# A change to a kernel

A Trainium2 kernel in raw Bass. Each change is traced through the code before it is run; then its result is given, and at the end why.

## The inputs

From the reference program:

~~~python
D_MODEL = 1024
BATCH = 1
SEQ = 256
DEPTH = 2
CHUNK = 64
N_MIXERS = 2
N_ATTN_LAYERS = (DEPTH + 1) // 2
N_HGRN_LAYERS = DEPTH // 2
A_HEADS = 8
A_HEAD_DIM = D_MODEL // (2 * A_HEADS)
A_QK_WIDTH = A_HEADS * 2 * A_HEAD_DIM
A_V_WIDTH = A_HEADS * 2 * A_HEAD_DIM
Q_BLOCK = 128
ROT_DIM = A_HEAD_DIM // 4
ROPE_THETA = 500000.0
H_EXPAND = 128
H_HEADS = D_MODEL // H_EXPAND
H_WIDTH = H_HEADS * H_EXPAND
H_VDIM = H_WIDTH // H_HEADS
N_EXPERTS = 64
N_GROUPS = 8
TOPK_GROUP = 4
TOP_K = 8
EXPERT_FF = D_MODEL // 4
ROUTED_SCALE = 2.5
MOE_BLOCK = 256
ALPHA = (2 * DEPTH) ** 0.25
BETA = (8 * DEPTH) ** -0.25
LN_EPS = 1e-5
kernel_name = "hybrid_diffattn_hgrn2_moe_deepnorm"
_drawn_inputs = setup_inputs
def setup_inputs(seed: int = 0) -> dict:
    key = jax.random.key(seed)
    ks = jax.random.split(key, 24)
    def nrm(k, shape, scale):
        return jax.random.normal(k, shape, jnp.float32) * scale
    x = nrm(ks[0], (BATCH, SEQ, D_MODEL), 1.0)
    attn_w_in = jnp.concatenate([
        nrm(ks[1], (N_ATTN_LAYERS, D_MODEL, 2 * A_QK_WIDTH), D_MODEL ** -0.5),
        nrm(ks[2], (N_ATTN_LAYERS, D_MODEL, A_V_WIDTH), BETA * D_MODEL ** -0.5)], axis=-1)
    attn_w_out = nrm(ks[3], (N_ATTN_LAYERS, A_V_WIDTH, D_MODEL), BETA * A_V_WIDTH ** -0.5)
    attn_lambda = nrm(ks[4], (N_ATTN_LAYERS, 4, A_HEAD_DIM), 0.1)
    attn_subln = 1.0 + nrm(ks[5], (N_ATTN_LAYERS, 2 * A_HEAD_DIM), 0.02)
    hgrn_w_in = jnp.concatenate([
        nrm(ks[6], (N_HGRN_LAYERS, D_MODEL, 2 * H_WIDTH), D_MODEL ** -0.5),
        nrm(ks[7], (N_HGRN_LAYERS, D_MODEL, H_WIDTH), BETA * D_MODEL ** -0.5),
        nrm(ks[8], (N_HGRN_LAYERS, D_MODEL, H_WIDTH), D_MODEL ** -0.5)], axis=-1)
    hgrn_w_out = nrm(ks[9], (N_HGRN_LAYERS, H_WIDTH, D_MODEL), BETA * H_WIDTH ** -0.5)
    hgrn_lower_bounds = nrm(ks[10], (DEPTH, H_WIDTH), 0.1)
    hgrn_norm = 1.0 + nrm(ks[11], (N_HGRN_LAYERS, H_VDIM), 0.02)
    moe_router = nrm(ks[12], (DEPTH, D_MODEL, N_EXPERTS), D_MODEL ** -0.5)
    moe_router_bias = nrm(ks[13], (DEPTH, N_EXPERTS), 0.01)
    moe_w_gate_up = nrm(ks[14], (DEPTH, N_EXPERTS, D_MODEL, 2 * EXPERT_FF), D_MODEL ** -0.5)
    moe_w_down = nrm(ks[15], (DEPTH, N_EXPERTS, EXPERT_FF, D_MODEL), BETA * EXPERT_FF ** -0.5)
    shared_w_gate_up = nrm(ks[16], (DEPTH, D_MODEL, 2 * EXPERT_FF), D_MODEL ** -0.5)
    shared_w_down = nrm(ks[17], (DEPTH, EXPERT_FF, D_MODEL), BETA * EXPERT_FF ** -0.5)
    ln_gain = 1.0 + nrm(ks[18], (DEPTH, 2, D_MODEL), 0.02)
    ln_bias = nrm(ks[19], (DEPTH, 2, D_MODEL), 0.02)
    return {"x": x, "attn_w_in": attn_w_in, "attn_w_out": attn_w_out, "attn_lambda": attn_lambda,
            "attn_subln": attn_subln, "hgrn_w_in": hgrn_w_in, "hgrn_w_out": hgrn_w_out,
            "hgrn_lower_bounds": hgrn_lower_bounds, "hgrn_norm": hgrn_norm, "moe_router": moe_router,
            "moe_router_bias": moe_router_bias, "moe_w_gate_up": moe_w_gate_up, "moe_w_down": moe_w_down,
            "shared_w_gate_up": shared_w_gate_up, "shared_w_down": shared_w_down,
            "ln_gain": ln_gain, "ln_bias": ln_bias}
def setup_inputs(seed=0):
    import zlib
    import numpy as np
    out = dict(_drawn_inputs(seed))
    spreads = {}
    factors = {'hgrn_lower_bounds': 5.786, 'hgrn_norm': 3.801}
    for name, (base, spread) in spreads.items():
        noise = np.random.default_rng([zlib.crc32(name.encode()), seed]).standard_normal(out[name].shape)
        drawn = base * np.exp(spread * noise) if base else spread * noise
        out[name] = jnp.asarray(drawn.astype(out[name].dtype))
    for name, factor in factors.items():
        out[name] = (out[name] * factor).astype(out[name].dtype)
    return out
~~~

## The kernel

This version passes the check below. Parts that the changes do not touch are left out, as marked.

~~~python
import math
from contextlib import ExitStack
import numpy as np
import concourse.bass as bass
from concourse import mybir
ALU = mybir.AluOpType
ACT = mybir.ActivationFunctionType
AX = mybir.AxisListType.X
F32 = mybir.dt.float32
F32R = mybir.dt.float32r
I32 = mybir.dt.int32
P = 128
SEQ, D = 256, 1024
TT = SEQ // P
J = D // P
DEPTH = 2
CHUNK = 64
BANK = 512
HALVES = D // BANK
HEADS = 8
SUB = 64
ROT = SUB // 4
RH = ROT // 2
ROPE_THETA = 500000.0
NE, NG, TOPG, TOPK = 64, 8, 4, 8
GE = NE // NG
FF = D // 4
FT = FF // P
SLOTS = 64
PAIRS = NE // 2
RESIDUAL_AT = 8
SHARED_AT = 20
BLOCKS = SEQ // SLOTS
EXTRA = NE * (BLOCKS - 1)
OVF = SEQ * TOPK // SLOTS
ROUTED_SCALE = 2.5
ALPHA = (2 * DEPTH) ** 0.25
EPS = 1e-5
BIG = 3.0e38
FORGET_MIN = 1e-19
LEVELS = [128, 64, 32, 16, 8, 4, 2, 1]
NO_SLOT = 999.0
LAMBDA_INIT = 0.8 - 0.6 * math.exp(-0.3 * 0)
CONST_WIDTHS = dict(ident=P, before=P, ones=P, cos=TT * RH, sin=TT * RH, amask=P + SEQ,
# ... lines 45 to 49 left out
CONSTS = _at
COMPACT = [m for m in LEVELS if m < 32] + [0]
def constants():
    c = np.zeros((P, CONSTS), np.float32)
    def put(name, value):
        a, b = CONST_AT[name]
        c[:, a:b] = value
# ... lines 57 to 82 left out
ITEMS = []
for _layer, _chunks in ((0, 6), (1, 8)):
    ITEMS += [("in", _layer, c) for c in range(_chunks)]
    ITEMS += [("out", _layer, c) for c in range(HALVES)]
    if _layer == 1:
        ITEMS.append(("ln", _layer, 0))
    ITEMS += [("sgu", _layer, 0), ("sdn", _layer, 0), ("ln", _layer, 1)]
ITEM = {item: k for k, item in enumerate(ITEMS)}
ATTN_COLUMNS = [0, 1024, 2048, 512, 1536, 2560]
HGRN_COLUMNS = [2048, 1024, 1536, 0, 512, 2560, 3072, 3584]
TURN_BANK = [4, 5, 4, 5, 0, 1, 2, 3]
def unit_bank(n):
    return n % 4 if n < 4 or n >= 12 else 6 + n % 2
def level_bank(i):
    return [4, 6, 4, 5, 6, 7, 4, 5, 6][i]
def build_trunk(nc, x_in, attn_w_in, attn_w_out, attn_lambda, attn_subln, hgrn_w_in, hgrn_w_out,
# ... lines 99 to 101 left out
    def sb(name, shape, dt=F32):
        return ctx.enter_context(nc.sbuf_tensor(name, shape, dt))
    def sem(name):
        return ctx.enter_context(nc.semaphore(name))
    with ctx:
# ... lines 107 to 118 left out
        alpha_hi, alpha_lo = sb("alpha_hi", [P, P], F32R), sb("alpha_lo", [P, P], F32R)
        y_hi = sb("y_hi", [P, HALVES, BANK], F32R)
        y_lo = sb("y_lo", [P, HALVES, BANK], F32R)
        work = sb("work", [P, 6144])
        w_router = sb("w_router", [P, J, NE])
# ... lines 124 to 126 left out
        ps = ctx.enter_context(nc.psum_tensor("ps", [P, 8, BANK], F32))
        def const(name, width=None):
            a, b = CONST_AT[name]
            return cst[:, a:b]
        ident = const("ident")
        GU, DN = J * 2 * FF, FT * D
        def gate_up_of(slot):
            w = w_gu[:, slot, :] if slot < 2 else odd[:, (slot - 2) * GU:(slot - 1) * GU]
            return w
        def down_of(slot):
            return w_dn[:, slot, :] if slot < 2 else odd[:, 2 * GU + (slot - 2) * DN:2 * GU + (slot - 1) * DN]
        def part(tensor, at, *shape):
            v = tensor[:, at:at + int(np.prod(shape))]
            names = "abcd"[:len(shape)]
            return v.rearrange(f"p ({' '.join(names)}) -> p {' '.join(names)}", **dict(zip(names, shape))) if len(shape) > 1 else v
# ... lines 142 to 173 left out
        ovf_cols = small[:, 68:70]
        stats = part(small, 203, TT, HALVES, 6)
        mean_var = part(small, 227, TT, 2)
        rstd, eps_var = part(small, 231, TT), part(small, 233, TT)
# ... lines 178 to 218 left out
        logit_ps, score_ok, chosen_ok, pos_ps, route_ok = sem("logit_ps"), sem("score_ok"), sem("chosen_ok"), sem("pos_ps"), sem("route_ok")
        ovf_cols_ok, ovf_row_ps, ovf_ok = sem("ovf_cols_ok"), sem("ovf_row_ps"), sem("ovf_ok")
        sh_ps, sh_silu, sh_hid, shT_ps, shT_ev = sem("sh_ps"), sem("sh_silu"), sem("sh_hid"), sem("shT_ps"), sem("shT_ev")
        pick_ok, xg_ps, xg_ev, gu_ps = sem("pick_ok"), sem("xg_ps"), sem("xg_ev"), sem("gu_ps")
        silu_ok, hid_ok, hidT_ps, hidT_ev = sem("silu_ok"), sem("hid_ok"), sem("hidT_ps"), sem("hidT_ev")
        dn_ps, yhi_ok, ylo_ok, moe_ps = sem("dn_ps"), sem("yhi_ok"), sem("ylo_ok"), sem("moe_ps")
        sdn_ps = sem("sdn_ps")
        mask_ok, alpha_ok = sem("mask_ok"), sem("alpha_ok")
        scores_clear, sq_ok = sem("scores_clear"), sem("sq_ok")
        dve_chain, act_chain = sem("dve_chain"), sem("act_chain")
        OV = [{n: sem(f"o{layer}_{n}") for n in ("gu_in", "dn_in", "pick", "xps", "xev", "gups", "silu", "hid", "tps", "tev", "dps", "yhi", "ylo", "done")}
              for layer in range(DEPTH)]
        block = ctx.enter_context(nc.Block())
        def rows(w):
            return w.rearrange("(p j) n -> p j n", j=J)
        def expert_gu(layer, e):
            w = moe_w_gate_up[layer]
            w = w[e] if isinstance(e, int) else w[bass.ds(e, 1)].rearrange("a d n -> (a d) n")
            return w.rearrange("(p j) n -> p (j n)", j=J)
        def expert_dn(layer, e):
            w = moe_w_down[layer]
            w = w[e] if isinstance(e, int) else w[bass.ds(e, 1)].rearrange("a d n -> (a d) n")
            return w.rearrange("(p j) n -> p (j n)", j=FT)
        def last_use(k):
            name, layer, c = ITEMS[k]
            return {"in": (proj_ps, 12 * layer + 2 * c + 2), "out": (outp_ps, 4 * layer + 2 * c + 2),
                    "ln": (x_ready, 4 * layer + 2 * c + 2), "sgu": (sh_ps, TT * (layer + 1)), "sdn": (sdn_ps, layer + 1)}[name]
        @block.sync
        def _(sp):
            def load_item(k):
# ... lines 249 to 252 left out
                if name == "in":
                    w, col = (attn_w_in, ATTN_COLUMNS[c]) if layer == 0 else (hgrn_w_in, HGRN_COLUMNS[c])
                    dst, src = buf.rearrange("p (j n) -> p j n", j=J), rows(w[0])[:, :, col:col + BANK]
                elif name == "out":
                    w = attn_w_out if layer == 0 else hgrn_w_out
                    dst = buf.rearrange("p (h n) -> p h n", h=HEADS)
                    src = w[0].rearrange("(h p) n -> p h n", p=P)[:, :, c * BANK:(c + 1) * BANK]
                elif name == "ln":
                    for i, v in enumerate((ln_gain, ln_bias)):
                        sp.dma_start(buf[:, i * D:(i + 1) * D], v[layer, c:c + 1, :].broadcast_to([P, D])).then_inc(stream_in[k % 2], 16)
                    return
                elif name == "sgu":
                    dst, src = buf, shared_w_gate_up[layer].rearrange("(p j) n -> p (j n)", j=J)
                else:
                    dst, src = buf[:, 0:DN], shared_w_down[layer].rearrange("(p j) n -> p (j n)", j=FT)
                sp.dma_start(dst, src).then_inc(stream_in[k % 2], 16)
            def load_pair(layer, p, e, u, parts=(0, 1), down_parts=(0, 1)):
                g = layer * PAIRS + p
                if not isinstance(g, int) or g >= 2:
                    sp.wait_ge(gu_ps, g - 1)
                for i in parts:
                    sp.dma_start(gate_up_of(2 * u + i), expert_gu(layer, e + i)).then_inc(gu_in[2 * u + i], 16)
                if not isinstance(g, int) or g >= 2:
                    sp.wait_ge(dn_ps, 2 * g - 2)
                for i in down_parts:
                    sp.dma_start(down_of(2 * u + i), expert_dn(layer, e + i)).then_inc(dn_in[2 * u + i], 16)
# ... lines 279 to 308 left out
            for layer in range(DEPTH):
# ... lines 310 to 337 left out
                s = OV[layer]
                sp.wait_ge(ovf_ok, layer + 1)
                n = sp.value_load(ovf_list[0:1, 0:1], min_val=0, max_val=OVF - 1)
                with sp.If(n > 0):
# ... lines 342 to 357 left out
        def _(pe):
            def item(name, layer, c):
                k = ITEM[name, layer, c]
                n = sum(2 if ITEMS[i][0] == "ln" else 1 for i in range(k % 2, k + 1, 2))
                pe.wait_ge(stream_in[k % 2], 16 * n)
                return stream[:, k % 2, :]
            def turn_x(b, tt):
                if b == 0:
                    pe.wait_ge(x_loaded[tt], 16)
                else:
                    pe.wait_ge(x_ready, 2 * (b - 1) + tt + 1)
                for j in range(J):
                    t = pe.transpose(ps[:, 2 * tt + j // 4, (j % 4) * P:(j % 4 + 1) * P],
                                     x[:, tt, j:D:J], ident)
                t.then_inc(xT_ps, 1)
            def xT_wait(b, tt):
                pe.wait_ge(xT_act, 2 * b + tt + 1)
                if b == 0 or tt == 1:
                    pe.wait_ge(xT_dve, b + tt + 1)
            def rows_unit(w, tt, n, js=range(J)):
                if n >= 4 and js[0] == 0:
                    pe.wait_ge(proj_ev, n - 3 if n >= 12 else max(n - 1, 4))
                for j in js:
                    t = pe.matmul(ps[:, unit_bank(n), :], xT[:, j, tt * P:(tt + 1) * P], w[:, j, :],
                                  start=(j == 0), stop=(j == J - 1))
                if js[-1] == J - 1:
                    t.then_inc(proj_ps, 1)
            def columns_unit(w, half, n):
                pe.wait_ge(proj_ev, n - 3)
                for i in range(2):
                    for j in range(J):
                        c = (2 * half + i) * P
                        t = pe.matmul(ps[:, n % 4, i * SEQ:(i + 1) * SEQ], w[:, j, c:c + P], xT[:, j, :],
                                      start=(j == 0), stop=(j == J - 1))
                t.then_inc(proj_ps, 1)
                return t
            def turn_heads(o, tt, hh, bank):
                for i in range(4):
                    h = 4 * hh + i
                    t = pe.transpose(ps[:, bank, i * P:(i + 1) * P], o[:, tt, h * P:(h + 1) * P], ident)
                t.then_inc(oT_ps, 1)
            def out_unit(layer, c, tt, heads):
                w = item("out", layer, c).rearrange("p (h n) -> p h n", h=HEADS)
                for h in heads:
                    t = pe.matmul(ps[:, tt * HALVES + c, :], oT[:, h, tt * P:(tt + 1) * P], w[:, h, :],
                                  start=(h == 0), stop=(h == HEADS - 1))
                if heads[-1] == HEADS - 1:
                    t.then_inc(outp_ps, 1)
# ... lines 406 to 414 left out
            def unit(n):
                rows_unit(item("in", 0, n // 2).rearrange("p (j n) -> p j n", j=J), n % 2, n)
# ... lines 417 to 429 left out
            def scores(h):
# ... lines 431 to 438 left out
                for m in range(2):
                    rows_m = slice(m * SUB, (m + 1) * SUB)
                    b = 2 * (h % 2) + m
                    pe.matmul(ps[:, b, 0:P + SEQ], ident_r, mask_r, start=True, stop=False, skip_group_check=True)
                    pe.matmul(ps[:, b, 0:P], a_qT[rows_m, h, 0:P], a_kT[rows_m, h, 0:P], start=False, stop=True,
                              skip_group_check=True)
                    t = pe.matmul(ps[:, b, P:P + SEQ], a_qT[rows_m, h, P:SEQ], a_kT[rows_m, h, :],
                                  start=False, stop=True, skip_group_check=True)
                t.then_inc(sc_ps, 1)
            def turn_diff(h):
                pe.wait_ge(diff_ok, h + 1)
                if h:
                    pe.wait_ge(dT_ev, h)
                for i in range(3):
                    t = pe.transpose(ps[:, 4, i * P:(i + 1) * P], diff[:, h % 2, i * P:(i + 1) * P], ident)
                t.then_inc(dT_ps, 1)
            def values(h):
                pe.wait_ge(dT_ev, h + 1)
                pe.wait_ge(proj_ev, 6 if h < 4 else 12)
                if h >= 2:
                    pe.wait_ge(o_ev, h - 1)
                v, dT, a = v_tok[:, :, h * P:(h + 1) * P], diffT[:, h % 2, :], SEQ * (h % 2)
                pe.matmul(ps[:, 5, a:a + P], dT[:, 0:P], v[:, 0, :], start=True, stop=True)
                pe.matmul(ps[:, 5, a + P:a + SEQ], dT[:, P:2 * P], v[:, 0, :], start=True, stop=False)
                pe.matmul(ps[:, 5, a + P:a + SEQ], dT[:, 2 * P:3 * P], v[:, 1, :], start=False, stop=True)\
                  .then_inc(pv_ps, 1)
            pe.wait_ge(vec_in, 64)
# ... lines 466 to 515 left out
            for tt in range(TT):
                turn_heads(a_o, tt, 1, 6 + tt)
            for c in range(HALVES):
                for tt in range(TT):
                    pe.wait_ge(oT_ev, 3 + tt)
                    out_unit(0, c, tt, range(4, HEADS))
            def gather(g, r, bank=4):
                if r == 0:
                    pe.wait_ge(pick_ok, g + 2)
                if bank == 4:
                    pe.wait_ge(xg_ev, 3 * g + r)
                for i in range(2):
                    j = 2 * r + i
                    for n, (tt, half) in enumerate([(tt, half) for tt in range(TT) for half in (x_hi, x_lo)]):
                        t = pe.matmul(ps[:, bank, i * 2 * P:(i + 1) * 2 * P].rearrange("p (u c) -> p u c", u=2),
                                      half[:, tt, j, :], pick[:, :, tt, :], start=(n == 0), stop=(n == 3))
                t.then_inc(xg_ps, 1)
            def turn_pick(g, u, gates, bank=4):
                if not isinstance(g, int) or g % PAIRS:
                    pe.wait_ge(xg_ev, 3 * g + (4, 2)[u])
                for tt in range(TT):
                    pe.transpose(ps[:, bank, tt * P:(tt + 1) * P], pick[:, u, tt, :].bitcast(F32), ident)
                for tt in range(TT):
                    t = pe.matmul(ps[:, bank, SEQ:SEQ + 2], pick[:, u, tt, :].bitcast(F32), gates(tt),
                                  start=(tt == 0), stop=(tt == TT - 1))
                t.then_inc(xg_ps, 1)
            def gate_up(g, u, turn, weights=gate_up_of, rounds=False, last=False):
                if not rounds:
                    pe.wait_ge(xg_ev, 3 * g + (4, 1)[u])
                for i in range(2):
                    pe.wait_ge(gu_in[2 * u + i], turn)
                for j in range(J):
                    if last and j == J // 2:
                        for i in range(2):
                            pe.wait_ge(tail_gu_in[i], 16 * (g // PAIRS + 1))
                    if rounds and j % 2 == 0:
                        pe.wait_ge(xg_ev, 3 * g + j // 2 + 1)
                    for i in range(2):
                        a, b = i * SLOTS, (i + 1) * SLOTS
                        t = pe.matmul(ps[a:b, 5, :], xg[:, u, j, a:b],
                                      weights(2 * u + i)[:, j * BANK:(j + 1) * BANK],
                                      start=(j == 0), stop=(j == J - 1))
                t.then_inc(gu_ps, 1)
            def turn_hidden(g, u, layer, first):
                pe.wait_ge(hid_ok, g + 1)
                if first:
                    pe.wait_ge(shT_ev, TT * layer + 1)
                for f in range(FT):
                    t = pe.transpose(ps[:, 6, f * P:(f + 1) * P], hid[:, u, f:FF:FT], ident)
                t.then_inc(hidT_ps, 1)
            def down(g, u, half, turn, last=False):
                if half == 0:
                    pe.wait_ge(hidT_ev, g + 1)
                    for i in range(2):
                        pe.wait_ge(dn_in[2 * u + i], turn)
                elif last:
                    for i in range(2):
                        pe.wait_ge(tail_dn_in[i], 16 * (g // PAIRS + 1))
                for f in range(FT):
                    for i in range(2):
                        a, b = i * SLOTS, (i + 1) * SLOTS
                        at = f * D + half * BANK
                        t = pe.matmul(ps[a:b, 5 + 2 * half, :], hidT[:, u, f, a:b],
                                      down_of(2 * u + i)[:, at:at + BANK], start=(f == 0), stop=(f == FT - 1))
                t.then_inc(dn_ps, 1)
            def scatter(g, u, half, first=False, last=False):
                pe.wait_ge(ylo_ok, 2 * g + half + 1)
                if half == 0:
                    pe.wait_ge(xg_ev, 3 * g + (5, 3)[u])
                for tt in range(TT):
                    for y in (y_hi, y_lo):
                        pe.matmul(ps[:, tt * HALVES + half, :], place[:, u, tt * P:(tt + 1) * P], y[:, half, :],
                                  start=first and y is y_hi, stop=last and y is y_lo, skip_group_check=True)
            def experts(layer):
                pe.wait_ge(router_in, 16 * (layer + 1))
# ... lines 591 to 597 left out
                def shared_gate_up(tt, js=range(J)):
                    w = item("sgu", layer, 0)
                    for j in js:
                        t = pe.matmul(ps[:, 5, :], xT[:, j, tt * P:(tt + 1) * P], w[:, j * BANK:(j + 1) * BANK],
                                      start=(j == 0), stop=(j == J - 1))
                    if js[-1] == J - 1:
                        t.then_inc(sh_ps, 1)
                shared_gate_up(0, range(J - 2))
                pe.wait_ge(chosen_ok, layer + 1)
                pos, before, ones = ps[:, 0, 0:P], const("before"), const("ones")
                pe.matmul(pos[:, 0:NE], before, chosen[:, 0, :], start=True, stop=True)
                pe.matmul(pos[:, NE:2 * NE], ones, chosen[:, 0, :], start=True, stop=False)
                pe.matmul(pos[:, NE:2 * NE], before, chosen[:, 1, :], start=False, stop=True)
                count = ps[:, 0, P:P + NE]
                pe.matmul(count, ones, chosen[:, 0, :], start=True, stop=False)
                pe.matmul(count, ones, chosen[:, 1, :], start=False, stop=True).then_inc(pos_ps, 1)
                shared_gate_up(0, range(J - 2, J))
                pe.wait_ge(x_split, TT * (layer + 1))
                base = layer * PAIRS
                def turn_shared(tt):
                    pe.wait_ge(sh_hid, TT * layer + tt + 1)
                    if tt:
                        pe.wait_ge(hidT_ev, base + SHARED_AT)
                    for f in range(FT):
                        t = pe.transpose(ps[:, 6, BANK // 2 + f * P:BANK // 2 + (f + 1) * P], hid[:, 1, f:FF:FT], ident)
                    t.then_inc(shT_ps, 1)
                def turn_list():
                    pe.wait_ge(ovf_cols_ok, layer + 1)
                    for i in range(2):
                        a = P + NE + i * OVF
                        t = pe.matmul(ps[0:1, 0, a:a + OVF], ovf_cols[:, i:i + 1], ident[:, 0:OVF], start=True, stop=True)
                    t.then_inc(ovf_row_ps, 1)
                def shared_down():
                    pe.wait_ge(shT_ev, TT * (layer + 1))
                    w = item("sdn", layer, 0)
                    for tt in range(TT):
                        for half in range(HALVES):
                            for f in range(FT):
                                t = pe.matmul(ps[:, tt * HALVES + half, :], sh_hidT[:, f * SEQ + tt * P:f * SEQ + (tt + 1) * P],
                                              w[:, f * D + half * BANK:f * D + (half + 1) * BANK],
                                              start=False, stop=False, skip_group_check=True)
                    t.then_inc(sdn_ps, 1)
                def residual():
                    pe.wait_ge(alpha_ok, 2)
                    for tt in range(TT):
                        for half in range(HALVES):
                            for a in (alpha_hi, alpha_lo):
                                for part_ in (x_hi, x_lo):
                                    pe.matmul(ps[:, tt * HALVES + half, :].rearrange("t (p j) -> t p j", j=J), a[:],
                                              part_[:, tt, :, 64 * half:64 * (half + 1)].rearrange("t j p -> t p j"),
                                              start=False, stop=False, skip_group_check=True)
                def gates(e):
                    return lambda tt: gate[:, tt, e:e + 2] if isinstance(e, int) else gate[:, tt, bass.ds(e, 2)]
                def step(p, e, u, turn, last=False, first=False):
                    g = base + p
                    ahead = u == 1 and not last
                    if isinstance(p, int) and p == 2:
                        k = ITEM["sdn", layer, 0]
                        gate_up(g, u, turn, lambda n: gate_up_of(n) if n else stream[:, k % 2, :])
                    else:
                        gate_up(g, u, turn, rounds=first, last=last)
                    if first:
                        turn_pick(base, 0, gates(0))
                        turn_list()
                        turn_shared(0)
                    if ahead:
                        gather(g + 1, 0)
                    if not first:
                        scatter(g - 1, 1 - u, 1, first=isinstance(p, int) and p == 1)
                    turn_hidden(g, u, layer, first)
                    if ahead:
                        gather(g + 1, 1)
                    if u == 0:
                        turn_pick(g + 1, 1, gates(e + 2))
                    down(g, u, 0, turn)
                    if ahead:
                        gather(g + 1, 2)
                    down(g, u, 1, turn, last)
                    if ahead:
                        gather(g + 1, 3)
                    if first:
                        pe.wait_ge(ovf_ok, layer + 1)
                    scatter(g, u, 0, first=first, last=last)
                    if ahead:
                        turn_pick(g + 1, 0, gates(e + 2))
                def steps(a, b):
                    with pe.Fori(a, b) as it:
                        for u in range(2):
                            step(it * 2 + u, it * 4 + 2 * u, u, it * 16 + (first_turn + 16))
                first_turn = 16 * (PAIRS // 2) * layer
                for r in range(4):
                    gather(base, r, bank=(1, 2, 3, 7)[r])
                pe.wait_ge(sh_hid, TT * layer + 1)
                for p in range(4):
                    step(p, 2 * p, p % 2, first_turn + 16 * (p // 2 + 1), first=(p == 0))
                steps(2, RESIDUAL_AT // 2)
                residual()
                steps(RESIDUAL_AT // 2, SHARED_AT // 2)
                shared_gate_up(1)
                turn_shared(1)
                shared_down()
                steps(SHARED_AT // 2, PAIRS // 2 - 1)
                for p in range(PAIRS - 2, PAIRS):
                    step(p, 2 * p, p % 2, first_turn + 16 * (p // 2 + 1), last=(p == PAIRS - 1))
                scatter(base + PAIRS - 1, 1, 1, last=True)
                s = OV[layer]
                n = pe.value_load(ovf_list[0:1, 0:1], min_val=0, max_val=OVF - 1)
                with pe.If(n > 0):
                    pe.drain().then_inc(s["done"], 1)
                    with pe.Fori(0, n) as i:
                        e = pe.value_load(ovf_list[0:1, bass.ds(i + 1, 1)], min_val=0, max_val=NE - 1)
                        pe.wait_ge(s["pick"], i + 1)
                        for r in range(2):
                            pe.wait_ge(s["xev"], i * 3 + (r + 1))
                            for c in range(4):
                                j = 4 * r + c
                                for k, (tt, half) in enumerate([(tt, half) for tt in range(TT) for half in (x_hi, x_lo)]):
                                    t = pe.matmul(ps[:, 4, c * P:(c + 1) * P], half[:, tt, j, :], pick[:, 0, tt, :],
                                                  start=(k == 0), stop=(k == 3))
                            t.then_inc(s["xps"], 1)
                        pe.wait_ge(s["xev"], i * 3 + 3)
                        for tt in range(TT):
                            pe.transpose(ps[:, 4, tt * P:(tt + 1) * P], pick[:, 0, tt, :].bitcast(F32), ident)
                        for tt in range(TT):
                            t = pe.matmul(ps[:, 4, SEQ:SEQ + 1], pick[:, 0, tt, :].bitcast(F32), gate[:, tt, bass.ds(e, 1)],
                                          start=(tt == 0), stop=(tt == TT - 1))
                        t.then_inc(s["xps"], 1)
                        pe.wait_ge(s["xev"], i * 3 + 4)
                        pe.wait_ge(s["gu_in"], i * 16 + 16)
                        for j in range(J):
                            t = pe.matmul(ps[:, 5, :], xg[:, 0, j, :], gate_up_of(0)[:, j * BANK:(j + 1) * BANK],
                                          start=(j == 0), stop=(j == J - 1))
                        t.then_inc(s["gups"], 1)
# ... lines 731 to 735 left out
                        pe.wait_ge(s["dn_in"], i * 16 + 16)
                        for half in range(HALVES):
                            for f in range(FT):
                                at = f * D + half * BANK
# ... lines 740 to 742 left out
                        pe.wait_ge(s["ylo"], i + 1)
                        for half in range(HALVES):
                            for tt in range(TT):
                                for y in (y_hi, y_lo):
                                    pe.matmul(ps[:, tt * HALVES + half, :], place[:, 0, tt * P:(tt + 1) * P], y[:, half, :],
                                              start=False, stop=(y is y_lo), skip_group_check=True)
                        pe.drain().then_inc(s["done"], 1)
                with pe.Else():
# ... lines 751 to 763 left out
            def level(i):
                m = LEVELS[i] if i < len(LEVELS) else 0
                if m:
                    pe.wait_ge(lev_ok, i + 1)
                    A = h_A[i % 3]
# ... lines 769 to 773 left out
                if m == 128:
                    for h in range(HEADS):
                        t = pe.matmul(ps[:, 4 + h // 4, (h % 4) * P:(h % 4 + 1) * P], A[:, h, 0:P], A[:, h, P:SEQ],
                                      start=True, stop=True)
                elif m == 64:
                    for h in range(HEADS):
                        for tt in range(TT):
                            k, a = h * TT + tt, tt * P
                            t = pe.matmul(ps[0:64, 6 + k // 8, (k % 8) * 64:(k % 8 + 1) * 64], A[:, h, a:a + 64],
                                          A[:, h, a + 64:a + P], start=True, stop=True)
                else:
                    for h in range(HEADS):
                        for tt in range(TT):
                            for q in range(4):
                                if m == 32 and q % 2:
                                    continue
                                k, a = h * TT + tt, tt * P + 32 * q
                                lhs = A[:, h, a:a + 32] if m else h_kT[:, h, a:a + 32]
                                rhs = A[:, h, a + 32:a + 64] if m == 32 else A[:, h, a:a + 32] if m else h_qT[:, h, a:a + 32]
                                t = pe.matmul(ps[32 * q:32 * q + 32, bank, 32 * k:32 * k + 32], lhs, rhs,
                                              start=True, stop=True)
                t.then_inc(lev_ps, 1)
            def unit(n, js=range(J)):
                rows_unit(item("in", 1, (n - 12) // 2).rearrange("p (j n) -> p j n", j=J), n % 2, n, js)
# ... lines 798 to 804 left out
            for tt in range(TT):
                for h in range(HEADS):
                    o = ps[:, 4 + 2 * tt + h // 4, (h % 4) * P:(h % 4 + 1) * P]
                    v = h_v[:, :, h * P:(h + 1) * P]
                    if tt == 1:
                        pe.matmul(o, cross[:, h, :], v[:, 0, :], start=True, stop=False)
                    t = pe.matmul(o, scoreT[:, h * TT + tt, :], v[:, tt, :], start=(tt == 0), stop=True)
                t.then_inc(ho_ps, 1)
            def turn_gated(hh, tt):
                pe.wait_ge(on_ok, 2 + 2 * hh + tt + 1)
                turn_heads(h_o, tt, hh, 4 + 2 * tt + hh)
# ... lines 816 to 832 left out
        def _(act):
            links = [0]
            def link(t):
                links[0] += 1
                t.then_inc(act_chain, 1)
                act.wait_ge(act_chain, links[0])
            def f(out_, in_, func=ACT.Copy, **kw):
                return nc.scalar.activation(out_, in_, func, **kw)
            def xT_copy(b, tt):
                act.wait_ge(xT_ps, 2 * b + tt + 1)
                n = 1 if b == 0 or tt == 1 else 2
                f(xT[:, 0:4 * n, tt * P:(tt + 1) * P].rearrange("p (a j) t -> p a j t", a=n),
                  ps[:, 2 * tt:2 * tt + n, :].rearrange("p a (j t) -> p a j t", j=4)).then_inc(xT_act, 1)
            def out_copy(n, tt, hh, bank, gain):
                act.wait_ge(oT_ps, n + 1)
                f(oT[:, 4 * hh:4 * hh + 4, tt * P:(tt + 1) * P], ps[:, bank, :].rearrange("p (h t) -> p h t", h=4),
                  scale=gain).then_inc(oT_ev, 1)
            def layer_norm(n):
                for tt in range(TT):
                    act.wait_ge(ln_var, 2 * n + tt + 1)
                    f(rstd[:, tt:tt + 1], eps_var[:, tt:tt + 1], ACT.Sqrt).then_inc(ln_std, 1)
                    if n < 3:
                        xT_copy(n + 1, tt)
            def split_x(n):
                for tt in range(TT):
                    act.wait_ge(x_ready, 2 * n + tt + 1)
                    f(x_hi[:, tt, :, :], x[:, tt, :].rearrange("t (p j) -> t j p", j=J)).then_inc(xhi_ok, 1)
# ... lines 860 to 865 left out
            def project(n):
                c, tt = n // 2, n % 2
                act.wait_ge(proj_ps, n + 1)
                f(qkv[:, c % 3, tt, (c // 3) * BANK:(c // 3 + 1) * BANK], ps[:, unit_bank(n), :]).then_inc(proj_ev, 1)
            def turned(r):
                act.wait_ge(turn_ps, r + 1)
                h = 4 * (r // 4)
                dst = a_qT if r % 4 < 2 else a_kT
                f(dst[:, h:h + 2, :], ps[:, TURN_BANK[r], :].rearrange("p (h t) -> p h t", h=2)).then_inc(turn_act, 1)
            def soften(h):
                act.wait_ge(nmax_ok, h + 1)
                for i, (tile, m) in enumerate(((0, 0), (0, 1), (1, 0), (1, 1))):
                    keys = slice(0, P) if tile == 0 else slice(P, P + SEQ)
                    t = f(probs[:, h % 2, m, keys], ps[:, 2 * (h % 2) + m, keys], ACT.Exp, scale=SUB ** -0.5,
                          bias=row_max[:, h % 2, i:i + 1], accum_out=row_sum[:, h % 2, i:i + 1])
                t.then_inc(probs_ok, 1)
            def weights(h):
                act.wait_ge(dT_ps, h + 1)
                f(diffT[:, h % 2, :], ps[:, 4, 0:P + SEQ]).then_inc(dT_ev, 1)
            def head_out(h):
                act.wait_ge(pv_ps, h + 1)
                o = ps[:, 5, SEQ * (h % 2):SEQ * (h % 2 + 1)].rearrange("p (a n) -> p a n", a=TT)
                f(a_o[:, :, h * P:(h + 1) * P], o)
                for tt in range(TT):
                    t = f(part(work, 4608, 2, P)[:, tt, :], o[:, tt, :], ACT.Square, accum_out=o_sq[:, tt * HEADS + h:tt * HEADS + h + 1])
                t.then_inc(o_ev, 1)
            def root(hh):
                act.wait_ge(ms_ok, hh + 1)
                v = o_sq.rearrange("p (a h) -> p a h", a=TT)[:, :, 4 * hh:4 * hh + 4]
                r = o_rs.rearrange("p (a h) -> p a h", a=TT)[:, :, 4 * hh:4 * hh + 4]
                f(r, v, ACT.Sqrt).then_inc(root_ok, 1)
# ... lines 897 to 939 left out
            def experts(layer):
# ... lines 941 to 944 left out
                def shared_silu(tt):
                    act.wait_ge(sh_ps, TT * layer + tt + 1)
                    f(silu[:, 1, :], ps[:, 5, 0:FF], ACT.Silu).then_inc(sh_silu, 1)
                def shared_turned(tt):
                    act.wait_ge(shT_ps, TT * layer + tt + 1)
                    f(sh_hidT.rearrange("p (f a c) -> p f a c", f=FT, a=TT)[:, :, tt, :],
                      ps[:, 6, BANK // 2:BANK].rearrange("p (f c) -> p f c", f=FT)).then_inc(shT_ev, 1)
                def gathered(g, r, bank=4):
                    act.wait_ge(xg_ps, 3 * g + r + 1)
                    f(xg[:, :, 2 * r:2 * r + 2, :].rearrange("p u j c -> p j u c"),
                      ps[:, bank, :].rearrange("p (j u c) -> p j u c", j=2, u=2)).then_inc(xg_ev, 1)
                def placed(g, u, bank=4):
                    act.wait_ge(xg_ps, 3 * g + (5, 3)[u])
                    f(place[:, u, :], ps[:, bank, 0:SEQ])
                    f(gate_slot[0:SLOTS, u:u + 1], ps[0:SLOTS, bank, SEQ:SEQ + 1])
                    f(gate_slot[SLOTS:P, u:u + 1], ps[SLOTS:P, bank, SEQ + 1:SEQ + 2]).then_inc(xg_ev, 1)
                def step(p, u, last=False, first=False):
                    g = base + p
                    ahead = u == 1 and not last
                    act.wait_ge(gu_ps, g + 1)
                    f(silu[:, u, :], ps[:, 5, 0:FF], ACT.Silu).then_inc(silu_ok, 1)
                    if first:
                        placed(g, 0)
                        shared_turned(0)
                    if ahead:
                        gathered(g + 1, 0)
                    act.wait_ge(hidT_ps, g + 1)
                    f(hidT[:, u, :, :], ps[:, 6, 0:SEQ].rearrange("p (f c) -> p f c", f=FT)).then_inc(hidT_ev, 1)
                    if ahead:
                        gathered(g + 1, 1)
                    if u == 0:
                        placed(g + 1, 1)
                    for half in range(HALVES):
                        act.wait_ge(dn_ps, 2 * g + half + 1)
                        f(y_hi[:, half, :], ps[:, 5 + 2 * half, :]).then_inc(yhi_ok, 1)
                        if ahead:
                            gathered(g + 1, 2 + half)
                    if ahead:
                        placed(g + 1, 0)
                def steps(a, b):
                    with act.Fori(a, b) as it:
                        for u in range(2):
                            step(it * 2 + u, u)
                shared_silu(0)
                for r in range(4):
                    gathered(base, r, bank=(1, 2, 3, 7)[r])
                step(0, 0, first=True)
                step(1, 1)
                steps(1, SHARED_AT // 2)
# ... lines 994 to 996 left out
                step(PAIRS - 2, 0)
                step(PAIRS - 1, 1, last=True)
                s = OV[layer]
                act.wait_ge(ovf_ok, layer + 1)
                n = act.value_load(ovf_list[0:1, 0:1], min_val=0, max_val=OVF - 1)
                with act.If(n > 0):
                    act.wait_ge(s["done"], 1)
                    act.drain().then_inc(s["xev"], 1)
                    with act.Fori(0, n) as i:
# ... lines 1006 to 1015 left out
                        act.wait_ge(s["dps"], i + 1)
                        for half in range(HALVES):
                            t = f(y_hi[:, half, :], ps[:, 5 + 2 * half, :])
                        t.then_inc(s["yhi"], 1)
# ... lines 1020 to 1023 left out
            def project_rows(n):
                c, tt = (0 if n < 14 else 1 if n < 24 else (n - 24) // 2), n % 2
                act.wait_ge(proj_ps, n + 1)
                dst = (h_v if n < 24 else h_gate)[:, tt, c * BANK:(c + 1) * BANK]
                f(dst, ps[:, n % 4, :], ACT.Copy if n < 24 else ACT.Silu).then_inc(proj_ev, 1)
# ... lines 1029 to 1037 left out
            def exponentials(i):
# ... lines 1039 to 1041 left out
                if m == 128:
                    f(A[:, :, 2 * CHUNK:3 * CHUNK], h_b[:, :, 2 * CHUNK:3 * CHUNK], ACT.Exp)
                    f(A[:, :, 0:2 * CHUNK], A[:, :, 0:2 * CHUNK], ACT.Exp)
                    f(A[:, :, 3 * CHUNK:], A[:, :, 3 * CHUNK:], ACT.Exp).then_inc(exp_ok, 1)
                elif m == 64:
                    a, b = (v.rearrange(quarter, c=4) for v in (A, h_b))
                    f(a[:, :, 1::2, :], b[:, :, 1::2, :], ACT.Exp)
# ... lines 1049 to 1051 left out
            def pieces(i):
                act.wait_ge(lev_ps, i + 1)
                if i == 0:
                    for b in range(2):
                        t = f(cross[:, 4 * b:4 * b + 4, :], ps[:, 4 + b, :].rearrange("p (h t) -> p h t", h=4))
                elif i == 1:
                    for b in range(2):
                        t = f(scoreT[0:64, 8 * b:8 * b + 8, 64:P], ps[0:64, 6 + b, :].rearrange("p (k t) -> p k t", k=8))
# ... lines 1060 to 1103 left out
        def _(dve):
            links = [0]
            def link(t):
                links[0] += 1
                t.then_inc(dve_chain, 1)
                dve.wait_ge(dve_chain, links[0])
# ... lines 1110 to 1112 left out
            def wait_item(name, layer, c):
                k = ITEM[name, layer, c]
                n = sum(2 if ITEMS[i][0] == "ln" else 1 for i in range(k % 2, k + 1, 2))
                dve.wait_ge(stream_in[k % 2], 16 * n)
                return stream[:, k % 2, :]
            def xT_copies(b):
                for tt in range(TT) if b == 0 else (1,):
                    dve.wait_ge(xT_ps, 2 * b + tt + 1)
                    nc.vector.tensor_copy(xT[:, 4:8, tt * P:(tt + 1) * P],
                                          ps[:, 2 * tt + 1, :].rearrange("p (j t) -> p j t", j=4)).then_inc(xT_dve, 1)
            def layer_norm(n, outp=None):
# ... lines 1124 to 1128 left out
                def add(tt, half):
                    cols = slice(half * BANK, (half + 1) * BANK)
                    link(stt(out=x[:, tt, cols], in0=x[:, tt, cols], scalar=ALPHA, in1=ps[:, tt * HALVES + half, :],
                             op0=ALU.mult, op1=ALU.add))
                    return nc.vector.bn_stats(stats[:, tt, half, :], x[:, tt, cols])
                def variance(tt, t):
                    link(t)
                    link(nc.vector.bn_aggr(mean_var[:, tt, :], stats[:, tt, :, :].rearrange("p a b -> p (a b)")))
                    ts_op(eps_var[:, tt:tt + 1], mean_var[:, tt, 1:2], EPS, None, ALU.add).then_inc(ln_var, 1)
                def finish(tt, source=None):
                    source = x[:, tt, :] if source is None else source
                    link(stt(out=x[:, tt, :], in0=source, scalar=mean_var[:, tt, 0:1], in1=w[:, 0:D],
                             op0=ALU.subtract, op1=ALU.mult))
                    dve.wait_ge(ln_std, 2 * n + tt + 1)
                    link(nc.vector.reciprocal(rstd[:, tt:tt + 1], rstd[:, tt:tt + 1]))
                    stt(out=x[:, tt, :], in0=x[:, tt, :], scalar=rstd[:, tt:tt + 1], in1=w[:, D:2 * D],
                        op0=ALU.mult, op1=ALU.add).then_inc(x_ready, 1)
                if outp is None:
                    dve.wait_ge(moe_ps, n // 2 + 1)
                    for tt in range(TT):
                        for half in range(HALVES):
                            t = nc.vector.bn_stats(stats[:, tt, half, :], ps[:, tt * HALVES + half, :])
                        variance(tt, t)
                        finish(tt, ps[:, tt * HALVES:(tt + 1) * HALVES, :].rearrange("p a b -> p (a b)"))
                else:
                    for half in range(HALVES):
                        for tt in range(TT):
                            dve.wait_ge(outp_ps, outp + half * TT + tt + 1)
# ... lines 1157 to 1160 left out
            def split_x(layer):
                for tt in range(TT):
                    dve.wait_ge(xhi_ok, TT * layer + tt + 1)
                    tt_op(x_lo[:, tt, :, :], x[:, tt, :].rearrange("t (p j) -> t j p", j=J),
                          x_hi[:, tt, :, :].bitcast(F32), ALU.subtract).then_inc(x_split, 1)
# ... lines 1166 to 1190 left out
            def rope(i):
                dve.wait_ge(proj_ev, (2, 4, 8, 10)[i])
                if i:
                    dve.wait_ge(rope_ok, i)
                v = (q_tok, k_tok)[i % 2].rearrange("p a (h s) -> p a h s", s=SUB)[:, :, HEADS * (i // 2):HEADS * (i // 2 + 1), :]
                x1, x2 = v[:, :, :, 0:RH], v[:, :, :, RH:ROT]
                for t_, a_, b_ in zip(rope_tmp, (x1, x2, x2, x1), (cos, sin, cos, sin)):
                    t = tt_op(t_, a_, b_, ALU.mult)
                link(t)
                tt_op(x1, rope_tmp[0], rope_tmp[1], ALU.subtract)
                tt_op(x2, rope_tmp[2], rope_tmp[3], ALU.add).then_inc(rope_ok, 1)
            def turned(r):
                dve.wait_ge(turn_ps, r + 1)
                h = 4 * (r // 4) + 2
                dst = a_qT if r % 4 < 2 else a_kT
                nc.vector.tensor_copy(dst[:, h:h + 2, :],
                                      ps[:, TURN_BANK[r], :].rearrange("p (h t) -> p h t", h=2)).then_inc(turn_dve, 1)
            def front(h):
                u = h % 2
                dve.wait_ge(sc_ps, h + 1)
                nc.vector.tensor_reduce(row_max[:, u, 0:2], ps[:, 2 * u:2 * u + 2, 0:P], AX, ALU.max)
                link(nc.vector.tensor_reduce(row_max[:, u, 2:4], ps[:, 2 * u:2 * u + 2, P:P + SEQ], AX, ALU.max))
                ts_op(row_max[:, u, :], row_max[:, u, :], -SUB ** -0.5, None, ALU.mult).then_inc(nmax_ok, 1)
# ... lines 1214 to 1230 left out
            def of_heads(v, hh):
                return v.rearrange("p (a h) -> p a h", a=TT)[:, :, 4 * hh:4 * hh + 4]
            def mean_square(hh):
                dve.wait_ge(o_ev, 4 * hh + 4)
                ts_op(of_heads(o_sq, hh), of_heads(o_sq, hh), 1.0 / P, EPS, ALU.mult, ALU.add).then_inc(ms_ok, 1)
            def norm_heads(hh):
                dve.wait_ge(root_ok, hh + 1)
                rs = of_heads(o_rs, hh)
                link(nc.vector.reciprocal(rs, rs))
                link(ts_op(rs, rs, 1.0 - LAMBDA_INIT, None, ALU.mult))
                for tt in range(TT):
                    v = a_o[:, tt, hh * BANK:(hh + 1) * BANK].rearrange("p (h n) -> p h n", h=4)
                    t = tt_op(v, v, rs[:, tt, :][:, :, None].broadcast_to([P, 4, P]), ALU.mult)
                t.then_inc(on_ok, 1)
# ... lines 1245 to 1330 left out
            def read_list(layer):
                dve.wait_ge(ovf_row_ps, layer + 1)
                nc.vector.tensor_copy(ovf_list[:, 0:1], flags_sum[0:1, EXTRA - 1:EXTRA])
                nc.vector.tensor_copy(ovf_list[:, 1:1 + 2 * OVF], ps[0:1, 0, P + NE:P + NE + 2 * OVF]).then_inc(ovf_ok, 1)
            def shared(layer, tt):
                dve.wait_ge(sh_silu, TT * layer + tt + 1)
                tt_op(hid[:, 1, :], silu[:, 1, :], ps[:, 5, FF:2 * FF], ALU.mult).then_inc(sh_hid, 1)
            def experts(layer):
# ... lines 1339 to 1343 left out
                def one_hot(g, e, u):
                    if u == 0 and (not isinstance(g, int) or g):
                        dve.wait_ge(xg_ps, 3 * g)
                    s = slot[:, :, e:e + 2] if isinstance(e, int) else slot[:, :, bass.ds(e, 2)]
                    tt_op(pick[:, u, :, :].rearrange("p a (e c) -> p a e c", e=2), iota,
                          s[:, :, :, None].broadcast_to([P, TT, 2, SLOTS]), ALU.is_equal).then_inc(pick_ok, 1)
                def step(p, e, u, more=True):
                    g = base + p
                    if u == 1 and more:
                        one_hot(g + 1, e + 2, 0)
                        one_hot(g + 2, e + 4, 1)
                    dve.wait_ge(silu_ok, g + 1)
                    dve.wait_ge(xg_ev, 3 * g + (5, 3)[u])
                    stt(out=hid[:, u, :], in0=silu[:, u, :], scalar=gate_slot[:, u:u + 1], in1=ps[:, 5, FF:2 * FF],
                        op0=ALU.mult, op1=ALU.mult).then_inc(hid_ok, 1)
                    for half in range(HALVES):
                        dve.wait_ge(yhi_ok, 2 * g + half + 1)
                        tt_op(y_lo[:, half, :], ps[:, 5 + 2 * half, :], y_hi[:, half, :].bitcast(F32),
                              ALU.subtract).then_inc(ylo_ok, 1)
                one_hot(base, 0, 0)
                one_hot(base + 1, 2, 1)
# ... lines 1365 to 1367 left out
                def steps(a, b):
                    with dve.Fori(a, b) as it:
                        for u in range(2):
                            step(it * 2 + u, it * 4 + 2 * u, u)
# ... lines 1372 to 1378 left out
                with dve.If(n > 0):
                    nc.vector.memset(pick[:, 0, :, SLOTS:P].bitcast(F32), 0.0)
                    with dve.Fori(0, n) as i:
# ... lines 1382 to 1390 left out
                        dve.wait_ge(s["yhi"], i + 1)
                        for half in range(HALVES):
                            t = tt_op(y_lo[:, half, :], ps[:, 5 + 2 * half, :], y_hi[:, half, :].bitcast(F32), ALU.subtract)
                        t.then_inc(s["ylo"], 1)
# ... lines 1395 to 1414 left out
            def exponents(i):
                m, A = LEVELS[i], h_A[i % 3]
                if i >= 3:
                    dve.wait_ge(lev_ps, i - 2)
                last = b4[:, :, :, CHUNK - 1:CHUNK]
                A4 = A.rearrange("p h (c t) -> p h c t", c=4)
                wide = [P, HEADS, CHUNK]
                if m == 128:
                    link(tt_op(c01, last[:, :, 0], last[:, :, 1], ALU.add))
                    tt_op(A4[:, :, 0], c01.broadcast_to(wide), b4[:, :, 0], ALU.subtract)
                    tt_op(A4[:, :, 1], last[:, :, 1].broadcast_to(wide), b4[:, :, 1], ALU.subtract)
                    t = tt_op(A4[:, :, 3], b4[:, :, 3], last[:, :, 2].broadcast_to(wide), ALU.add)
                elif m == 64:
                    t = tt_op(A4[:, :, 0::2], last[:, :, 0::2].broadcast_to([P, HEADS, 2, CHUNK]), b4[:, :, 0::2], ALU.subtract)
                else:
                    a, b = (v.rearrange("p h t -> p (h t)").rearrange("p (n s m) -> p n s m", s=2, m=m) for v in (A, h_b))
# ... lines 1431 to 1434 left out
            def factors(i):
                m, A = LEVELS[i], h_A[i % 3]
                dve.wait_ge(exp_ok, i + 1)
                if i == 0:
                    dve.wait_ge(proj_ev, 22)
                a, q, k = (v.rearrange("p h t -> p (h t)").rearrange("p (n s m) -> p n s m", s=2, m=m) for v in (A, h_qT, h_kT))
                tt_op(a[:, :, 1], a[:, :, 1], q[:, :, 1], ALU.mult)
                tt_op(a[:, :, 0], a[:, :, 0], k[:, :, 0], ALU.mult).then_inc(lev_ok, 1)
            def merge(i):
                dve.wait_ge(lev_ps, i + 1)
                if i > 3:
                    dve.wait_ge(lev_dve, i - 3)
                which = masks[:, (i - 3) * 32:(i - 2) * 32][:, None, :].broadcast_to([P, HEADS * TT, 32])
                nc.vector.copy_predicated(compact, which, ps[:, level_bank(i), :].rearrange("p (k t) -> p k t", k=HEADS * TT))\
                  .then_inc(lev_dve, 1)
# ... lines 1450 to 1484 left out
_INS = ["x", "attn_w_in", "attn_w_out", "attn_lambda", "attn_subln", "hgrn_w_in", "hgrn_w_out",
        "hgrn_lower_bounds", "hgrn_norm", "moe_router", "moe_router_bias", "moe_w_gate_up", "moe_w_down",
        "shared_w_gate_up", "shared_w_down", "ln_gain", "ln_bias"]
def kernel(**inputs):
    import concourse.bacc as bacc
    from concourse.bass_utils import run_bass_kernel_spmd
    nc = bacc.Bacc("TRN2", target_bir_lowering=False, num_devices=1)
    floats, masks = constants()
    arrays = {f"in_{name}": np.ascontiguousarray(inputs[name]) for name in _INS}
    arrays["in_constants"], arrays["in_level_masks"] = floats, masks
    args = [nc.dram_tensor(name, a.shape, mybir.dt.from_np(a.dtype), kind="ExternalInput").ap() for name, a in arrays.items()]
    out = nc.dram_tensor("out", (1, SEQ, D), F32, kind="ExternalOutput").ap()
    build_trunk(nc, *args, out)
    return run_bass_kernel_spmd(nc, [arrays], core_ids=[0]).results[0]["out"]
~~~

## The check

Each version is built for the chip and then run in the instruction-level simulator with its race detector on. The run must end, and the outputs must be finite and agree with the reference within bounds. A version can fail by a data race, a semaphore race, a deadlock, NaN or inf, wrong values, a read of memory that it has not written, or a refusal by the build. The simulator fills memory that was never written with NaN and refuses most reads of bytes that still belong to an earlier tile. The race detector takes semaphore waits and drains, with what follows from them, as order. Queue order serves between TensorE's matmuls and transposes, except in the row-tile case below; on another engine it does not order a compute instruction's write after an earlier compute instruction's read, whatever the distance. It also counts as data races, when nothing orders them, two engines on one PSUM bank and 32-partition quadrant, reads included; two matmuls from different row tiles of one tiling mode into one bank and quadrant; and two Pool instructions in which different Q7 cores both read or both write the same 16 partitions, the cores being counted from each operand's start partition. A wait on an engine's compute instruction covers its earlier compute instructions. Most reads of SBUF or PSUM bytes last written under another tensor's name are refused, padding included.

## Change 1, to the kernel above

~~~diff
--- before.py
+++ after.py
@@ -662,8 +662,12 @@
                         turn_shared(0)
                     if ahead:
                         gather(g + 1, 0)
-                    if not first:
-                        scatter(g - 1, 1 - u, 1, first=isinstance(p, int) and p == 1)
+                    if isinstance(p, int) and p == 1:
+                        pe.wait_ge(ovf_ok, layer + 1)
+                        for half in range(HALVES):
+                            scatter(g - 1, 0, half, first=True)
+                    elif not first:
+                        scatter(g - 1, 1 - u, 1)
                     turn_hidden(g, u, layer, first)
                     if ahead:
                         gather(g + 1, 1)
@@ -675,9 +679,8 @@
                     down(g, u, 1, turn, last)
                     if ahead:
                         gather(g + 1, 3)
-                    if first:
-                        pe.wait_ge(ovf_ok, layer + 1)
-                    scatter(g, u, 0, first=first, last=last)
+                    if not first:
+                        scatter(g, u, 0, last=last)
                     if ahead:
                         turn_pick(g + 1, 0, gates(e + 2))
                 def steps(a, b):
~~~

### Trace

1. The diff, in order.
   - Hunk 1, in PE `step`: the trip `p == 1` now waits `ovf_ok >= layer + 1` and calls `scatter(g - 1, 0, half, first=True)` for both halves (banks 0, 2, then 1, 3). Other trips after the first still call `scatter(g - 1, 1 - u, 1)`, now without `first`.
   - Hunk 2, at the end of `step`: on `p == 0` both `pe.wait_ge(ovf_ok, layer + 1)` and `scatter(g, u, 0, first=True)` are gone. Other trips keep `scatter(g, u, 0, last=last)`.
   - Buffers read: `place[:, 0]`, `y_hi`, `y_lo`. Semaphores waited on: `ylo_ok`, `xg_ev`, `ovf_ok`.

2. Are the accumulation flags still right? In layer 0, trip 1 gives `scatter(0, 0, 0, first=True)`: `start` on the `y_hi` matmul for banks 0 and 2. The half 1 call does the same for banks 1 and 3. Then `scatter(1, 1, 0)` at the end of trip 1 adds to banks 0 and 2, and trip 2 adds half 1 of pair 1 to banks 1 and 3. `residual` and `shared_down` come later and add. Each bank is started once, before its first addition.

3. Are banks 0 to 3 free at the new place? Bank 0 held `pos`, `count` and the list row. `read_list` reads that row and then raises `ovf_ok`, which is still waited on before the first start. Banks 1, 2 and 3 held the first gathers; `gate_up` with `rounds=True` in trip 0 waits `xg_ev` up to 4, after ACT's copies of those banks. That closes the banks.

4. Could the moved `ovf_ok` wait hang? `turn_list` is still issued in trip 0. PE now asks for `ovf_ok` later than before, having issued more work, so DVE cannot be starved by this move. `ylo_ok >= 1` and `>= 2` depend on trip 0's `down`, already issued. No cycle shows.

5. Are `y_hi`, `y_lo` and `place[:, 0]` kept until the later scatters? ACT rewrites `y_hi[:, 0]` in trip 1 after `dn_ps >= 3`, which comes from `down(1, 1, 0)`, issued on PE after both moved scatters. `y_lo` follows `yhi_ok`. `placed(2, 0)` needs the `turn_pick(2, 0)` increment at the end of trip 1. These operands stay intact.

6. Which waits left with the removed block? `scatter(0, 0, 0)` began with `pe.wait_ge(ylo_ok, 2 * g + half + 1)`, that is `ylo_ok >= 1`, at the end of trip 0. What PE does next is `gate_up(1, 1, ...)`, which writes `ps[a:b, 5, :]`. Bank 5 is also the output of `down(0, 0, 0)`, because `5 + 2 * half` is 5 for half 0. Two readers of it exist: ACT's `f(y_hi[:, half, :], ps[:, 5 + 2 * half, :])` after `dn_ps >= 1`, and DVE's `tt_op(y_lo[:, half, :], ps[:, 5 + 2 * half, :], ...)` after `yhi_ok >= 1`, which then raises `ylo_ok` to 1.

7. Does anything else hold `gate_up(1, 1)` behind those readers? After `down(0, 0, 0)`, PE runs `down(0, 0, 1)`, which for `half == 1` without `last` waits for nothing. Trip 0 has `ahead` false, so no gather follows. Then `gate_up` waits `xg_ev >= 3 * 1 + 1 = 4`. ACT reaches 4 with the four first `gathered` calls, and 5 and 6 with `placed(0, 0)` and `placed(1, 1)`, all before its first `y_hi` copy in program order. The remaining waits are `gu_in[2]` and `gu_in[3]`, raised by weight loads; the printed `load_pair` waits on `gu_ps` and `dn_ps`, never on `ylo_ok`. The `turn` value counts DMAs only.

8. Does a later wait come too late? `gather(2, 0)` waits `xg_ev >= 6` and the moved scatter waits `ylo_ok >= 1`, but both stand after `gate_up(1, 1)` in the PE stream. So the matmul with `start=(j == 0)` can overwrite bank 5 while ACT copies it and before DVE subtracts from it. The Trainium skill's PSUM page says that two engines on one bank and quadrant at once collide, reads included, and asks for a semaphore guard by bank.

9. Do other trips lose the same guard? From trip 1 on, `scatter(g, u, 0)` still waits `ylo_ok >= 2g + 1` before the next `gate_up`. Bank 7 of trip 0 is next written by `down(1, 1, 1)`, after the moved scatter's `ylo_ok >= 2`. Only the boundary between trips 0 and 1 is open, once in each layer (in layer 1, `xg_ev >= 100` is likewise met before the copy).

10. Weighing: the flags, the operands and the overflow wait survive the move. The lost `ylo_ok >= 1` leaves bank 5 with a PE write unordered against ACT and DVE reads on every schedule. Wrong values may also follow, but the forecast is that the race detector reports bank 5 first.

Verdict before the run: it fails with a data race (chance of passing: 4 in 100).

### Result

The version failed with a data race.

~~~text
PsumBankConflict: PSUM bank conflict (core 0): Activation READ(ps) and the earlier PE WRITE(ps) both use PSUM bank 5, partitions 0-31, and nothing orders them: the earlier instruction is PE instruction #409 and engine Activation is only synchronized with PE instructions through #400.
Prior Instruction I-1020 :  PE Matmult out=[dt.float32@ps_set+2560:[[4096, 64], [1, 512]]] in=[dt.float32@odd_set+1024:[[12288, 128], [1, 512]], dt.float32@work_set+1280:[[6144, 128], [1, 64]]] start_tensor_calc=False stop_tensor_calc=False tile_size=(128, 64) tile_position=(0, 0) 
Current Instruction I-4461 : ACT Activation wait:S[dn_ps]>=1 out=[dt.float32r@y_hi_set:[[1024, 128], [1, 512]]] in=[dt.float32@ps_set+2560:[[4096, 128], [1, 512]], 0, 1, 0] func=ActivationFunctionType.Copy  update:S[yhi_ok]++1
~~~

## Trying a fix

Steps 6 to 8 found it: PE instruction #409, reading `odd_set`, is `gate_up(1, 1)` writing bank 5; Activation's `dn_ps>=1` copy knows PE only through #400. The repair must restore `ylo_ok >= 2 * g + 1` before it, without moving the scatter back; trip 0's end suffices.

~~~diff
--- before.py
+++ after.py
@@ -682,4 +682,6 @@
                     if not first:
                         scatter(g, u, 0, last=last)
+                    else:
+                        pe.wait_ge(ylo_ok, 2 * g + 1)
                     if ahead:
                         turn_pick(g + 1, 0, gates(e + 2))
~~~

DVE raises `ylo_ok` after its bank 5 read, which itself follows ACT's copy through `yhi_ok`, so the wait orders both readers before `gate_up(1, 1)`. The count is the one the removed scatter used, 65 in layer 1, and needs only `down(0, 0, 0)`, already issued, so no new cycle appears. The moved scatters keep their own `ylo_ok`, `xg_ev` and `ovf_ok` waits. Left-out lines remain a small risk. Chance of passing: 94 in 100.

The patched version passed the check.

The pass shows that `ylo_ok >= 2 * g + 1` in the new `else` closes the open bank 5 boundary in the simulator; the patched version was not run on a chip. The fault is cured with no more order than bank 5 needs. The scatter itself stays in trip 1, but PE again waits at the end of trip 0 for the two readers, so `gate_up(1, 1)` cannot overlap them.

## Why change 1 failed

The deciding rule comes from the message and the Trainium skill's PSUM page: accesses of two engines to one bank and quadrant need an order, reads included. Before the change, the wait inside trip 0's scatter supplied it, because DVE's increment follows ACT's copy. A chip could be harmed too, where the two accesses overlap in time: that page has a TensorE write against a ScalarE read raise `PSUM_COLLISION` and return wrong data.

The trace in hindsight. The forecast of the trace was right. Steps 6 to 8 decided it and hold: the wait that left with the scatter, bank 5 as the shared output of `down` and `gate_up`, and `xg_ev >= 4` met before ACT's copy. Recounted, 3 × 1 + 1 is 4, and layer 1 gives 3 × 33 + 1 = 100. The failing run names ACT's read; DVE's read and layer 1 follow from the code but were not reported. The patched version keeps the moved starts, operands and `ovf_ok` wait, and its pass shows no further fault in the simulator. Step 7 rested in part on left-out lines, since the calls that load slots 2 and 3 are not printed; the message, which shows the slot 2 matmul unordered with ACT's read, bears it out.

To carry over. When a call that contains a wait is moved later in its engine's stream, list what that wait also guarded for the instructions formerly behind it, and check that each of them is still ordered after the other engines' accesses that it conflicts with. In PSUM any access by another engine to the same bank and quadrant conflicts, reads included.
